# Dilated attention: softmax row sums of most steps moved from the scalar engine to the vector engine, and warm-up matmuls dropped from the step loop

A Trainium2 kernel in raw Bass, reviewed for correctness before it was run.

## The reference

~~~python
import math
import jax, jax.numpy as jnp
from jax import lax
import numpy as np
D_MODEL = 1024
BATCH = 1
SEQ = 512
DEPTH = 2
N_MIXERS = 2
EPS = 1e-6
POOL_WINDOWS = (2, 4, 8, 16)
N_POOL_GROUPS = len(POOL_WINDOWS)
POOL_GROUP_DIM = D_MODEL // N_POOL_GROUPS
HEAD_DIM = 64
N_HEADS = D_MODEL // HEAD_DIM
D_ATTN = N_HEADS * HEAD_DIM
ATTN_PATTERNS = ((128, 1), (512, 4), (2048, 16))
N_ATTN_GROUPS = len(ATTN_PATTERNS)
HEAD_GROUPS = tuple(N_HEADS // N_ATTN_GROUPS + (1 if g < N_HEADS % N_ATTN_GROUPS else 0) for g in range(N_ATTN_GROUPS))
ROPE_THETA = 10000.0
D_FF = -(-8 * D_MODEL // (3 * 256)) * 256
N_POOL_LAYERS = (DEPTH + 1) // 2
N_ATTN_LAYERS = DEPTH // 2
NEG_INF = -1e30
def rmsnorm(x, g):
    xf = x.astype(jnp.float32)
    y = xf * lax.rsqrt(jnp.mean(xf * xf, axis=-1, keepdims=True) + EPS)
    return (y * g.astype(jnp.float32)).astype(x.dtype)
def rope(t):
    S, hd = t.shape[1], t.shape[-1]
    inv_freq = 1.0 / (ROPE_THETA ** (jnp.arange(0, hd, 2, dtype=jnp.float32) / hd))
    ang = jnp.arange(S, dtype=jnp.float32)[:, None] * inv_freq[None, :]
    ang = jnp.concatenate([ang, ang], axis=-1)[None, :, None, :]
    tf = t.astype(jnp.float32)
    t1, t2 = tf[..., : hd // 2], tf[..., hd // 2 :]
    rot = jnp.concatenate([-t2, t1], axis=-1)
    return (tf * jnp.cos(ang) + rot * jnp.sin(ang)).astype(t.dtype)
def pool_mixer(h, w_in, w_group, scale, w_out):
    B, S, _ = h.shape
    u = jnp.einsum('bsd,de->bse', h, w_in).reshape(B, S, N_POOL_GROUPS, POOL_GROUP_DIM)
    cs = jnp.cumsum(u.astype(jnp.float32), axis=1)
    pos = jnp.arange(S)
    outs = []
    for g, w in enumerate(POOL_WINDOWS):
        c = cs[:, :, g]
        lag = jnp.pad(c, ((0, 0), (w, 0), (0, 0)))[:, :S]
        cnt = jnp.minimum(pos + 1, w).astype(jnp.float32)[None, :, None]
        outs.append((c - lag) / cnt - u[:, :, g].astype(jnp.float32))
    p = jnp.stack(outs, axis=2).astype(h.dtype)
    z = jnp.einsum('bsgc,gce->bsge', p, w_group).reshape(B, S, D_MODEL) * scale
    return jnp.einsum('bsd,de->bse', z, w_out)
def dilated_window_attention(q, k, v, window, dilation):
    B, S, H, hd = q.shape
    w = window // dilation
    L = S // dilation
    nb = -(-L // w)
    Lp = nb * w
    def to_blocks(t):
        t = t.reshape(B, L, dilation, H, hd)
        t = jnp.pad(t, ((0, 0), (0, Lp - L), (0, 0), (0, 0), (0, 0)))
        return t.reshape(B, nb, w, dilation, H, hd)
    qb, kb, vb = to_blocks(q), to_blocks(k), to_blocks(v)
    def with_prev(t):
        prev = jnp.concatenate([jnp.zeros_like(t[:, :1]), t[:, :-1]], axis=1)
        return jnp.concatenate([prev, t], axis=2)
    kc, vc = with_prev(kb), with_prev(vb)
    s = jnp.einsum('bnqrhd,bnkrhd->bnrhqk', qb, kc).astype(jnp.float32)
    qi = jnp.arange(w)[:, None]
    kj = jnp.arange(2 * w)[None, :]
    dist = w + qi - kj
    key_idx = jnp.arange(nb)[:, None, None] * w - w + kj[None]
    mask = (dist >= 0)[None] & (dist <= w)[None] & (key_idx >= 0)
    s = jnp.where(mask[None, :, None, None], s, NEG_INF)
    m = jnp.max(s, axis=-1, keepdims=True)
    e = jnp.exp(s - m)
    den = jnp.sum(e, axis=-1, keepdims=True)
    p = (e / den).astype(v.dtype)
    o = jnp.einsum('bnrhqk,bnkrhd->bnqrhd', p, vc)
    lse = (m + jnp.log(den))[..., 0]
    lse = jnp.transpose(lse, (0, 1, 4, 2, 3))
    o = o.reshape(B, Lp, dilation, H, hd)[:, :L].reshape(B, S, H, hd)
    lse = lse.reshape(B, Lp, dilation, H)[:, :L].reshape(B, S, H)
    return o, lse
def attn_mixer(h, w_qkv, w_out):
    B, S, _ = h.shape
    qkv = jnp.einsum('bsd,de->bse', h, w_qkv).reshape(B, S, 3, N_HEADS, HEAD_DIM)
    q = rope(qkv[:, :, 0]) * jnp.asarray(HEAD_DIM ** -0.5, dtype=h.dtype)
    k = rope(qkv[:, :, 1])
    v = qkv[:, :, 2]
    outs, lses = [], []
    start = 0
    for (window, dilation), n_g in zip(ATTN_PATTERNS, HEAD_GROUPS):
        sl = slice(start, start + n_g)
        o_g, lse_g = dilated_window_attention(q[:, :, sl], k[:, :, sl], v[:, :, sl], window, dilation)
        outs.append(o_g)
        lses.append(jax.nn.logsumexp(lse_g, axis=-1) - math.log(n_g))
        start += n_g
    alpha = jax.nn.softmax(jnp.stack(lses, axis=-1), axis=-1)
    merged = jnp.concatenate(
        [o_g * (N_ATTN_GROUPS * alpha[:, :, g]).astype(o_g.dtype)[:, :, None, None] for g, o_g in enumerate(outs)],
        axis=2,
    ).reshape(B, S, D_ATTN)
    return jnp.einsum('bse,ed->bsd', merged, w_out)
def swiglu(h, w_gate, w_up, w_down):
    g = jnp.einsum('bsd,df->bsf', h, w_gate)
    u = jnp.einsum('bsd,df->bsf', h, w_up)
    return jnp.einsum('bsf,fd->bsd', jax.nn.silu(g) * u, w_down)
def first_inputs(seed: int = 0) -> dict:
    key = jax.random.key(seed)
    ks = jax.random.split(key, 14)
    f32 = jnp.float32
    nrm = lambda k, shape, fan_in: jax.random.normal(k, shape, f32) * (fan_in ** -0.5)
    return {
        "x": jax.random.normal(ks[0], (BATCH, SEQ, D_MODEL), f32),
        "norm_mix": 1.0 + 0.05 * jax.random.normal(ks[1], (DEPTH, D_MODEL), f32),
        "norm_ffn": 1.0 + 0.05 * jax.random.normal(ks[2], (DEPTH, D_MODEL), f32),
        "norm_final": 1.0 + 0.05 * jax.random.normal(ks[3], (D_MODEL,), f32),
        "pool_w_in": nrm(ks[4], (N_POOL_LAYERS, D_MODEL, D_MODEL), D_MODEL),
        "pool_w_group": nrm(ks[5], (N_POOL_LAYERS, N_POOL_GROUPS, POOL_GROUP_DIM, POOL_GROUP_DIM), POOL_GROUP_DIM),
        "pool_scale": 1.0 + 0.1 * jax.random.normal(ks[6], (N_POOL_LAYERS, D_MODEL), f32),
        "pool_w_out": nrm(ks[7], (N_POOL_LAYERS, D_MODEL, D_MODEL), D_MODEL),
        "attn_w_qkv": nrm(ks[8], (N_ATTN_LAYERS, D_MODEL, 3 * D_ATTN), D_MODEL),
        "attn_w_out": nrm(ks[9], (N_ATTN_LAYERS, D_ATTN, D_MODEL), D_ATTN),
        "ffn_w_gate": nrm(ks[10], (DEPTH, D_MODEL, D_FF), D_MODEL),
        "ffn_w_up": nrm(ks[11], (DEPTH, D_MODEL, D_FF), D_MODEL),
        "ffn_w_down": nrm(ks[12], (DEPTH, D_FF, D_MODEL), D_FF),
    }
def first_block(x, norm_mix, norm_ffn, norm_final, pool_w_in, pool_w_group, pool_scale, pool_w_out,
              attn_w_qkv, attn_w_out, ffn_w_gate, ffn_w_up, ffn_w_down):
    for i in range(DEPTH):
        h = rmsnorm(x, norm_mix[i])
        j = i // N_MIXERS
        if i % N_MIXERS == 0:
            y = pool_mixer(h, pool_w_in[j], pool_w_group[j], pool_scale[j], pool_w_out[j])
        else:
            y = attn_mixer(h, attn_w_qkv[j], attn_w_out[j])
        x = x + y
        h = rmsnorm(x, norm_ffn[i])
        x = x + swiglu(h, ffn_w_gate[i], ffn_w_up[i], ffn_w_down[i])
    return rmsnorm(x, norm_final)
MIX_WIDTH = D_MODEL
SGU_CHUNK = 128
SGU_WIDTH = MIX_WIDTH // 2
SGU_GROUPS = 4
SGU_GROUP_DIM = SGU_WIDTH // SGU_GROUPS
ATT_WIDTH = MIX_WIDTH - SGU_WIDTH
ATT_HEAD_DIM = 64
ATT_HEADS = ATT_WIDTH // ATT_HEAD_DIM
IDX_HEADS = 4
IDX_HEAD_DIM = 64
TOPK_MAX = 256
ROPE_THETA_2 = 500000.0
ROPE_FRACTION = 4
D_FF_2 = 2816
Q_BLOCK = 128
RMS_EPS = 1e-6
N_MOD = 9
OFF_SGU_U = 0
OFF_SGU_V = OFF_SGU_U + SGU_WIDTH
OFF_Q = OFF_SGU_V + SGU_WIDTH
OFF_K = OFF_Q + ATT_WIDTH
OFF_V = OFF_K + ATT_WIDTH
OFF_IQ = OFF_V + ATT_WIDTH
OFF_IK = OFF_IQ + IDX_HEADS * IDX_HEAD_DIM
OFF_IW = OFF_IK + IDX_HEAD_DIM
PROJ_WIDTH = OFF_IW + IDX_HEADS
def rms_norm(x, g):
    xf = x.astype(jnp.float32)
    y = xf * lax.rsqrt(jnp.mean(xf * xf, axis=-1, keepdims=True) + RMS_EPS)
    return (y * g.astype(jnp.float32)).astype(x.dtype)
def modulate(h, shift, scale):
    return h * (1 + scale[:, None, :]) + shift[:, None, :]
def swiglu_2(h, w_in, w_out):
    g, u = jnp.split(h @ w_in, 2, axis=-1)
    return (jax.nn.silu(g) * u) @ w_out
def rope_tables(positions, rot_dim):
    inv_freq = ROPE_THETA_2 ** (-jnp.arange(0, rot_dim, 2, dtype=jnp.float32) / rot_dim)
    ang = positions.astype(jnp.float32)[..., None] * inv_freq
    return jnp.cos(ang)[:, :, None, :], jnp.sin(ang)[:, :, None, :]
def partial_rope(x, cos, sin):
    half = cos.shape[-1]
    rot = 2 * half
    xr = x[..., :rot].astype(jnp.float32)
    x1, x2 = xr[..., :half], xr[..., half:]
    out = jnp.concatenate([x1 * cos - x2 * sin, x2 * cos + x1 * sin], axis=-1).astype(x.dtype)
    return jnp.concatenate([out, x[..., rot:]], axis=-1)
def chunked_sgu(u, v, w_s, b_s):
    B, S, _ = u.shape
    n_chunk = S // SGU_CHUNK
    v = v.reshape(B, n_chunk, SGU_CHUNK, SGU_GROUPS, SGU_GROUP_DIM)
    causal = jnp.tril(jnp.ones((SGU_CHUNK, SGU_CHUNK), dtype=bool))
    w = jnp.where(causal[None], w_s, 0).astype(v.dtype)
    mixed = jnp.einsum('gts,bnsgc->bntgc', w, v) + b_s.T[None, None, :, :, None].astype(v.dtype)
    return u * mixed.reshape(B, S, SGU_WIDTH)
def dsa_attention(q, k, v, qi, ki, wi):
    B, S = q.shape[0], q.shape[1]
    top_k = min(TOPK_MAX, S // 4)
    n_blk = S // Q_BLOCK
    def to_blocks(a):
        return a.reshape((B, n_blk, Q_BLOCK) + a.shape[2:]).swapaxes(0, 1)
    t_blocks = jnp.arange(S, dtype=jnp.int32).reshape(n_blk, Q_BLOCK)
    key_pos = jnp.arange(S, dtype=jnp.int32)
    ki_f = ki.astype(jnp.float32)
    scale = ATT_HEAD_DIM ** -0.5
    def one_block(args):
        qb, qib, wib, tb = args
        logits = jax.nn.relu(jnp.einsum('bqhd,bsd->bqhs', qib.astype(jnp.float32), ki_f))
        score = jnp.einsum('bqh,bqhs->bqs', wib.astype(jnp.float32), logits)
        causal = key_pos[None, :] <= tb[:, None]
        score = jnp.where(causal[None], score, -jnp.inf)
        _, idx = lax.top_k(score, top_k)
        valid = idx <= tb[None, :, None]
        kg = jax.vmap(lambda kb, ib: kb[ib])(k, idx)
        vg = jax.vmap(lambda vb, ib: vb[ib])(v, idx)
        s = jnp.einsum('bqhd,bqkhd->bhqk', qb, kg).astype(jnp.float32) * scale
        s = jnp.where(valid[:, None], s, -jnp.inf)
        p = jax.nn.softmax(s, axis=-1).astype(vg.dtype)
        return jnp.einsum('bhqk,bqkhd->bqhd', p, vg)
    out = lax.map(one_block, (to_blocks(q), to_blocks(qi), to_blocks(wi), t_blocks))
    return out.swapaxes(0, 1).reshape(B, S, ATT_WIDTH)
def token_mix(h, cos, sin, w_in, sgu_w, sgu_b, w_out):
    B, S, _ = h.shape
    p = h @ w_in
    u = jax.nn.gelu(p[..., OFF_SGU_U:OFF_SGU_V], approximate=False)
    va = jax.nn.gelu(p[..., OFF_SGU_V:OFF_Q], approximate=False)
    a_out = chunked_sgu(u, va, sgu_w, sgu_b)
    q = partial_rope(p[..., OFF_Q:OFF_K].reshape(B, S, ATT_HEADS, ATT_HEAD_DIM), cos, sin)
    k = partial_rope(p[..., OFF_K:OFF_V].reshape(B, S, ATT_HEADS, ATT_HEAD_DIM), cos, sin)
    v = p[..., OFF_V:OFF_IQ].reshape(B, S, ATT_HEADS, ATT_HEAD_DIM)
    qi = partial_rope(p[..., OFF_IQ:OFF_IK].reshape(B, S, IDX_HEADS, IDX_HEAD_DIM), cos, sin)
    ki = partial_rope(p[..., OFF_IK:OFF_IW][:, :, None, :], cos, sin)[:, :, 0, :]
    wi = p[..., OFF_IW:PROJ_WIDTH]
    b_out = dsa_attention(q, k, v, qi, ki, wi)
    return jnp.concatenate([a_out, b_out], axis=-1) @ w_out
def second_inputs(seed: int = 0) -> dict:
    key = jax.random.key(seed)
    ks = jax.random.split(key, 24)
    f32 = jnp.float32
    L, D = DEPTH, D_MODEL
    def nrm(k, shape, scale):
        return jax.random.normal(k, shape, f32) * scale
    x = jax.random.normal(ks[0], (BATCH, SEQ, D), f32)
    c = jax.random.normal(ks[1], (BATCH, D), f32)
    positions = (jnp.arange(SEQ, dtype=jnp.int32)[None, :]
                 + jax.random.randint(ks[2], (BATCH, 1), 0, 4096, dtype=jnp.int32))
    return {
        "x": x,
        "c": c,
        "positions": positions,
        "ada_w": nrm(ks[3], (L, D, N_MOD * D), 0.5 * D ** -0.5),
        "ada_b": nrm(ks[4], (L, N_MOD * D), 0.01),
        "norm_ffn1": 1.0 + nrm(ks[5], (L, D), 0.02),
        "ffn1_w_in": nrm(ks[6], (L, D, 2 * D_FF_2), D ** -0.5),
        "ffn1_w_out": nrm(ks[7], (L, D_FF_2, D), D_FF_2 ** -0.5),
        "norm_mix": 1.0 + nrm(ks[8], (L, D), 0.02),
        "mix_w_in": nrm(ks[9], (L, D, PROJ_WIDTH), D ** -0.5),
        "sgu_w": nrm(ks[10], (L, SGU_GROUPS, SGU_CHUNK, SGU_CHUNK), SGU_CHUNK ** -0.5),
        "sgu_b": 1.0 + nrm(ks[11], (L, SGU_GROUPS, SGU_CHUNK), 0.02),
        "mix_w_out": nrm(ks[12], (L, MIX_WIDTH, D), MIX_WIDTH ** -0.5),
        "norm_ffn2": 1.0 + nrm(ks[13], (L, D), 0.02),
        "ffn2_w_in": nrm(ks[14], (L, D, 2 * D_FF_2), D ** -0.5),
        "ffn2_w_out": nrm(ks[15], (L, D_FF_2, D), D_FF_2 ** -0.5),
        "final_norm": 1.0 + nrm(ks[16], (D,), 0.02),
    }
def second_block(x, c, positions, ada_w, ada_b, norm_ffn1, ffn1_w_in, ffn1_w_out,
              norm_mix, mix_w_in, sgu_w, sgu_b, mix_w_out,
              norm_ffn2, ffn2_w_in, ffn2_w_out, final_norm):
    cos, sin = rope_tables(positions, ATT_HEAD_DIM // ROPE_FRACTION)
    cos, sin = cos.astype(x.dtype), sin.astype(x.dtype)
    c_act = jax.nn.silu(c)
    for l in range(DEPTH):
        mod = c_act @ ada_w[l] + ada_b[l]
        sh1, sc1, g1, sh2, sc2, g2, sh3, sc3, g3 = jnp.split(mod, N_MOD, axis=-1)
        h = modulate(rms_norm(x, norm_ffn1[l]), sh1, sc1)
        x = x + 0.5 * g1[:, None, :] * swiglu_2(h, ffn1_w_in[l], ffn1_w_out[l])
        h = modulate(rms_norm(x, norm_mix[l]), sh2, sc2)
        x = x + g2[:, None, :] * token_mix(h, cos, sin, mix_w_in[l], sgu_w[l], sgu_b[l], mix_w_out[l])
        h = modulate(rms_norm(x, norm_ffn2[l]), sh3, sc3)
        x = x + 0.5 * g3[:, None, :] * swiglu_2(h, ffn2_w_in[l], ffn2_w_out[l])
    return rms_norm(x, final_norm)
def setup_inputs(seed=0):
    out = dict(first_inputs(seed))
    for name, value in second_inputs(seed + 1).items():
        if name != "x":
            out[name + "_2"] = value
    return out
def reference(
    x, norm_mix, norm_ffn, norm_final, pool_w_in, pool_w_group, pool_scale, pool_w_out,
    attn_w_qkv, attn_w_out, ffn_w_gate, ffn_w_up, ffn_w_down, c_2, positions_2, ada_w_2,
    ada_b_2, norm_ffn1_2, ffn1_w_in_2, ffn1_w_out_2, norm_mix_2, mix_w_in_2, sgu_w_2, sgu_b_2,
    mix_w_out_2, norm_ffn2_2, ffn2_w_in_2, ffn2_w_out_2, final_norm_2,
):
    x = first_block(
        x, norm_mix, norm_ffn, norm_final, pool_w_in, pool_w_group, pool_scale, pool_w_out,
        attn_w_qkv, attn_w_out, ffn_w_gate, ffn_w_up, ffn_w_down,
    )
    return second_block(
        x, c_2, positions_2, ada_w_2, ada_b_2, norm_ffn1_2, ffn1_w_in_2, ffn1_w_out_2,
        norm_mix_2, mix_w_in_2, sgu_w_2, sgu_b_2, mix_w_out_2, norm_ffn2_2, ffn2_w_in_2,
        ffn2_w_out_2, final_norm_2,
    )
_drawn_inputs = setup_inputs
def setup_inputs(seed=0):
    import zlib
    import numpy as np
    out = dict(_drawn_inputs(seed))
    spreads = {}
    factors = {'ada_b_2': 3.999,
     'norm_ffn1_2': 8.0,
     'norm_mix_2': 6.584,
     'sgu_b_2': 8.0,
     'norm_ffn2_2': 8.0,
     'final_norm_2': 2.73}
    for name, (base, spread) in spreads.items():
        noise = np.random.default_rng([zlib.crc32(name.encode()), seed]).standard_normal(out[name].shape)
        drawn = base * np.exp(spread * noise) if base else spread * noise
        out[name] = __import__('jax').numpy.asarray(drawn.astype(out[name].dtype))
    for name, factor in factors.items():
        out[name] = (out[name] * factor).astype(out[name].dtype)
    return out
~~~

## The kernel before

This version passed the check below.

Parts that the change does not touch are left out, as marked.

~~~python
from contextlib import ExitStack
import numpy as np
import concourse.bass as bass
from concourse import mybir
P = 128
S = 512
D = 1024
KC = D // P
NB = S // P
DFF = 2816
NF = DFF // P
HD = 64
EPS = 1e-6
NEG = -1e30
TAKEN = -3e38
SLAB = 1024
RAW = 4
SPL = 2
POOL_LO = (10, 23)
BLOCKED = (2, 3, 4, 5)
F32 = mybir.dt.float32
FR = mybir.dt.float32r
I32 = mybir.dt.int32
ACT = mybir.ActivationFunctionType
ALU = mybir.AluOpType
AX_X = mybir.AxisListType.X
POOL_WINDOWS = (2, 4, 8, 16)
HEAD_GROUPS = ((0, 6), (6, 11), (11, 16))
TOPK = 128
SGU_GROUPS = 4
IDX_HEADS = 4
N_MOD = 9
ADA_GATE_UP = {0: 0, 1: 15}
ADA_DOWN = {0: range(10, 15), 1: range(25, 30), 2: range(30, 32), 3: range(32, 36)}
ADA_UNITS = 2 * N_MOD
OFF_U, OFF_VA, OFF_Q, OFF_K, OFF_V, OFF_IQ, OFF_IK, OFF_IW = 0, 512, 1024, 1536, 2048, 2560, 2816, 2880
VEC_ROWS = {}
# ... lines 38 to 42 left out
N_VEC = _at
TRI = [64 * b * (b + 1) for b in range(NB + 1)]
def constants():
# ... lines 46 to 59 left out
    ang = np.tile(ang, (4, 1)).astype(np.float64)
# ... lines 61 to 94 left out
def program(nc, x, norm_mix, norm_ffn, norm_final, pool_w_in, pool_w_group, pool_scale, pool_w_out,
# ... lines 96 to 98 left out
    with ExitStack() as ctx:
        arena_at = (nc.sbuf_base + 31) // 32 * 32
        ctx.enter_context(nc.sbuf_tensor("arena", [P, 212480 // 4], F32))
# ... lines 102 to 139 left out
        REG_END = reg + 2 * NF * S * 4
# ... lines 141 to 150 left out
        T_AT = reg + NF * S * 4
# ... lines 152 to 173 left out
        BF = mybir.dt.bfloat16
# ... lines 175 to 197 left out
        SCORE_AT = reg + (16 + 4 + 6 + 4 + 4) * S * 4
# ... lines 199 to 207 left out
        UT_AT = reg + (16 + 4 + 6) * S * 4
# ... lines 209 to 213 left out
        bank = [ctx.enter_context(nc.psum_tensor(f"bank{i}", [P, S], F32)) for i in range(8)]
        def sem(name):
            return ctx.enter_context(nc.semaphore(name))
# ... lines 217 to 257 left out
        s_dveT2 = sem("staged_tile_out_by_dve")
        s_rot = sem("rotated_tile_ready")
        s_roth = sem("rotated_hi_ready")
        s_postmm = sem("post_mm_done")
        s_post = sem("post_done")
        s_iw = sem("index_weights_mm")
        s_wi = sem("index_weights_ready")
        s_iwT = sem("index_weights_staged")
        s_tab = sem("rope_angle_ready")
        s_sin = sem("rope_table_ready")
        s_wtr = sem("sgu_w_transposed")
        s_wT = sem("sgu_w_ready")
        s_idxmm = sem("index_scores_mm")
        s_relu = sem("index_relu_ready")
        s_idx = sem("index_score_added")
        s_mask = sem("topk_mask_ready")
        s_sgumm = sem("sgu_mm_done")
        s_sgu = sem("sgu_out_ready")
        s_scmm = sem("scores_mm")
        s_masked = sem("scores_masked")
        s_exp = sem("exp_done")
        s_tr = sem("probs_transposed")
        s_pth = sem("probsT_hi_ready")
        s_pt = sem("probsT_ready")
        s_vn = sem("v_scaled_by_rstd")
        s_vh = sem("v_hi_ready")
        s_vl = sem("v_lo_ready")
        s_coefs = sem("block_coefs_repeated")
        s_coefs0 = sem("coefs_of_two_heads_repeated")
        s_pv = sem("pv_done")
        s_o = sem("o_out")
        s_ov = sem("o_out_by_vector")
        s_aw = sem("alpha_exponent_ready")
        s_ae = sem("alpha_exp_done")
        s_on = sem("o_scaled")
        s_otr = sem("coef_spread")
        s_ynat = sem("y_natural_ready")
        s_out = [sem(f"out_block{b}_stored") for b in range(NB)]
        s_gate = sem("gate_scaled_by_rstd")
        s_up = sem("up_scaled_by_rstd")
        s_wide = sem("rstd_in_sbuf")
        s_sumT = sem("head_sums_turned")
        s_sumA = sem("head_sums_in_token_order")
# ... lines 301 to 327 left out
        ROTATED = ("q", "k", "iq", "ik")
# ... lines 329 to 347 left out
        PRODUCT_LOAD = {0: 0, 3: 2, 5: 3}
        PRODUCT_SUM = {1: 1, 2: 2, 4: 3, 6: 4}
        SLOT_BACK = (3, 3, 3, 7, 4, 4, 4)
# ... lines 351 to 365 left out
        KEPT = [{2: "n5", 3: "n7", 4: "n8", 5: "n10"}[f] for f in BLOCKED]
        HT0 = {name: 8 * i for i, name in enumerate(["n5", "n6", "n7", "n8", "n9", "n10"])}
        SCALED_AFTER = {0: "n0", 1: "n1", 2: "n2", 3: "n3"}
        GAIN_ROW = {0: VEC_ROWS["norm_mix"], 1: VEC_ROWS["norm_ffn"], 2: VEC_ROWS["norm_mix"] + KC, 3: VEC_ROWS["norm_ffn"] + KC}
        X_BANKS = (2, 3, 4, 6)
# ... lines 371 to 377 left out
        SPREAD_BANKS = (6, 7, 4, 5)
        ON0 = [0, 9, 17]
        OUT_BANK = {"pool_out": 4, "out0": 0, "out1": 0, "out2": 0}
        STEP_BANKS = (0, 1, 6, 7)
        MIX_BANKS = (0, 1, 6)
        TILE_U = 15
        SGU_AT = {20: (0, 1), 22: (2, 3)}
        ROUNDS = {12: 1, 13: 1, 14: 2, 15: 3, 16: 3, 17: 2, 18: 2, 19: 2}
        LAST_ROUNDS = {20: 1, 21: 5, 22: 2}
        MIX_ROUNDS = range(0, 8)
        assert sum(ROUNDS.values()) == TOPK // 8 == sum(LAST_ROUNDS.values()) + len(MIX_ROUNDS)
        V0 = [0, 8, 12]
        ACT0 = {"pool": 0} | {f: 8 + NF * f for f in range(6)}
        A0 = []
        for pair_at in range(0, HEAD_GROUPS[0][1], 2):
            for h in (pair_at, pair_at + 1):
                A0.append((h, 0, [(4 * h, 0, 0, 0, P, 0), (4 * h + 1, P, 0, P, 2 * P, P)]))
            for h in (pair_at, pair_at + 1):
                A0.append((h, 3, [(4 * h + 2, 2 * P, P, 0, 2 * P, P), (4 * h + 3, 3 * P, 2 * P, 2 * P, 2 * P, P)]))
        for g in (1, 2):
            for h in range(*HEAD_GROUPS[g]):
                A0.append((h, 0, [(4 * h + r, r * P, r * P, r * P, P, (2 + g) * P) for r in range(4)]))
        LAST_STEP = {h: s for s, (h, _, _) in enumerate(A0)}
        DONE_AT = {s: h for h, s in LAST_STEP.items()}
        V_EARLY = 6
        V_STEP = {12: 6, 15: 7}
        DILATED = HEAD_GROUPS[0][1]
        O_VECTOR = (6, 8, 10, 12)
        ATT = [dict(nh=16, u0=0, h0=0, nu=len(A0), b=a1), dict(nh=8, u0=len(A0), h0=16 - len(O_VECTOR), p0=16, nu=32, b=a2),
               dict(nh=8, u0=len(A0) + 32, h0=24 - len(O_VECTOR), p0=48, nu=32, b=a2)]
        def o_count(h, by_vector):
            return sum((g in O_VECTOR) == by_vector for g in range(h + 1))
        def sum_col(n, u):
            at = 24 * n + u if u < 4 * DILATED else 48 + 40 * n + u - 4 * DILATED
            return a1["sums"][:, at:at + 1]
        def width(step):
            return sum(n for _, _, _, _, n, _ in step[2])
        def value_lo(c):
            return a1["vl"][:, c, :] if c < 2 else a1["vl_more"][:, c - 2, :]
        def by_class(ap):
            return ap.rearrange("p (j r) -> p r j", r=4)
        def classes(ap):
            return ap.rearrange("p (r j) -> p r j", r=4)
        AT0, DT0, a, d = {}, {}, 0, 0
        for name in N0:
            AT0[name], DT0[name] = a, d
            if name == "pool_in":
                a += 8
            elif name.startswith("ffn") and int(name[3:]) not in BLOCKED:
                a += NF
                d += NF
            elif name.startswith("proj"):
                a += sum(len(t) for _, t in (A1_GROUPS if name == "proj0" else A2_GROUPS))
        FILL, at = {}, 2
        for u in range(18):
            n = 2 if u < 6 else 1
            FILL[u] = range(at, at + n)
            at += n
        FILL_END = (range(at, at + 2), range(at + 2, 32))
        OUT_SPLIT = {u + 1: s // 8 + 2 for u in FILL for s in FILL[u] if s % 8 == 7 and s < 24}
        PART_AT = {u + 1: s // 4 for u in FILL for s in FILL[u] if s % 4 == 3}
        RING = []
# ... lines 440 to 443 left out
        RING_AT = {entry: i for i, entry in enumerate(RING)}
        def ring_bank(kind, n):
            return bank[2 + RING_AT[kind, n] % 2]
        INDEX_SLOTS = (7, 9, 11)
# ... lines 448 to 540 left out
        def _(pool):
# ... lines 542 to 552 left out
            def mix_tables(m):
                pool.wait_ge(s_used, N0[f"proj{m}"])
                if m == 0:
                    pool.wait_ge(s_adastep, 8 * ADA_GATE_UP[1])
                    pool.dma_start(a1["cos"][:], rope_c.rearrange("p (n s) -> p n s", s=S)).then_inc(s_phaseld, 16)
                    pool.dma_start(a1["masks"][:, 0:3 * P], masks_c[0, :, 0:3 * P]).then_inc(s_phaseld, 16)
                    for g in (1, 2):
                        pool.dma_start(a1["masks"][:, (2 + g) * P:(3 + g) * P], masks_c[g, :, 0:P]).then_inc(s_phaseld, 16)
                    return
                l = m - 1
# ... lines 563 to 606 left out
        PHASE_LD = [64, 64 + 64, 64 + 128]
        @block.scalar
        def _(act):
# ... lines 610 to 625 left out
            def square_chunk(q, k):
# ... lines 627 to 631 left out
                if k == 0:
                    if q and q != 5:
                        act.wait_ge(s_sd, nth(q - 1))
                    if q == 5:
                        act.wait_ge(s_alo, ACT0[1] + NF)
                    nc.scalar.activation(total, xT[:, 0, :], ACT.Square, scale=size).then_inc(s_sq, 1)
                else:
                    if k >= 3:
                        act.wait_ge(s_sum, sum_count(q, k - 2))
                    nc.scalar.activation(part, xT[:, k, :], ACT.Square, scale=size).then_inc(s_sq, 1)
            def gain_col(name, k):
                r = VEC_ROWS[name] + k
                return vec[:, r:r + 1]
            def gained_hi(q, k):
                act.wait_ge(s_x, 8 * q + k + 1)
                r = GAIN_ROW[q] + k
                nc.scalar.activation(h_hi[:, k, :], xT[:, k, :], ACT.Identity, scale=vec[:, r:r + 1]).then_inc(s_hhi, 1)
            def deviation(q):
                act.wait_ge(s_mean, q)
                if q == 2:
                    nc.scalar.activation(sd_turned[:, 0, :], bank[7][:, NB:2 * NB], ACT.Sqrt, bias=small[:, 65:66])
                nc.scalar.activation(sd4[:, 0, :], bank[7][:, 0:NB], ACT.Sqrt, bias=small[:, 65:66]).then_inc(s_sd, 1)
            def token_squares(b):
                act.wait_ge(s_xin[1], 16 * NB)
                link(nc.scalar.activation(row_squares[:, b, :], x_nat[:, b, :], ACT.Square, scale=D ** -0.5, accum_out=sd4[:, 3, b:b + 1]))
            def first_deviation():
                nc.scalar.activation(sd4[:, 0, :], sd4[:, 3, :], ACT.Sqrt, bias=small[:, 65:66]).then_inc(s_sd, 1)
            def root_table():
                nc.scalar.activation(scratch1[:], small[:, 65:66], ACT.Sqrt)
            def silu_table():
                nc.scalar.activation(scratch1[:], small[:, 65:66], ACT.Silu)
            def norm_tail(q, hname, shift):
# ... lines 664 to 667 left out
                else:
                    act.wait_ge(s_mean, nth(q) - 1)
                    nc.scalar.activation(sd4[:, 0, :], bank[7][:, 0:NB], ACT.Sqrt, bias=small[:, 65:66]).then_inc(s_sd, 1)
                if shift is not None and shift % 72 != 24:
                    silu_table()
                base = H0[hname]
                for k in range(KC):
# ... lines 675 to 678 left out
                    else:
                        if k == 0:
                            act.wait_ge(s_mod, 18 if shift < 72 else 36)
                        nc.scalar.activation(h_hi[:, k, :], src, ACT.Identity,
                                             bias=mod[:, shift + k:shift + k + 1]).then_inc(s_hhi, 1)
            def residual_squares(q, ks):
                for k in ks:
# ... lines 686 to 700 left out
            def blocked_ffn(f):
# ... lines 702 to 719 left out
                def sum_hi(x):
# ... lines 721 to 724 left out
                    for k in range(4):
                        add = shift_sums[:, l, which, k:k + 1] if x == 0 else mod[:, shift + 4 + k:shift + 5 + k]
                        nc.scalar.activation(s_tile[:, x, 0, k, :], sum_f[:, x, k, :], ACT.Identity, bias=add).then_inc(s_shi, 1)
                def body(p, i, last=False):
                    m, e, muls = n + 4 + 7 * p, 30 * o + 3 * p, 22 * o + 2 * (p + 1)
# ... lines 730 to 827 left out
            def out_rest(name, q_next):
# ... lines 829 to 831 left out
                for j in range(4):
# ... lines 833 to 837 left out
                    residual_squares(q_next, (2 * j + 1,))
            def project(m, groups, bufs):
                nb, at = N0[f"proj{m}"], AT0[f"proj{m}"]
                n, tile, staged = nb, 0, 0
# ... lines 842 to 850 left out
                for g, (slabs, tiles) in enumerate(groups + [(0, [])]):
# ... lines 852 to 881 left out
                    for kind, idx in turning:
# ... lines 883 to 887 left out
                        if kind == "v":
                            aux = bank[4 + (staged - len(turning) + turning.index((kind, idx))) % 2]
                            act.wait_ge(s_postmm, PO0[m] + staged - len(turning) + turning.index((kind, idx)) + 1)
                            nc.scalar.activation(bufs["vNh"][:, :, idx * P:(idx + 1) * P], aux[:].rearrange("p (b d) -> p b d", d=P),
                                                 ACT.Copy).then_inc(s_vh, 1)
# ... lines 893 to 933 left out
            def mix(m):
# ... lines 935 to 937 left out
                def probs_hi(u):
                    n = (u // 8 + 1) * P
                    act.wait_ge(s_tr, u0 + u + 1)
                    if u >= 3:
                        act.wait_ge(s_pv, t["p0"] + u - 2)
                    nc.scalar.activation(b_["PTh"][:, u % 3, 0:n], ring_bank("probs", u)[:, 0:n], ACT.Copy).then_inc(s_pth, 1)
                def repeat_coefs(b):
                    act.wait_ge(s_on, ON0[m] + 2 * b + 1)
# ... lines 946 to 962 left out
                for u in range(nu):
# ... lines 964 to 967 left out
                    nc.scalar.activation(b_["P"][:, u % 2, 0:n], bank[MIX_BANKS[u % 3]][:, 0:n], ACT.Exp, scale=-1.0,
                                         bias=b_["nmx"][:, u:u + 1], accum_out=b_["den"][:, u:u + 1]).then_inc(s_exp, 1)
                    if u:
                        probs_hi(u - 1)
# ... lines 972 to 985 left out
            def dilated_attention():
                nh, b_, n_steps = 16, a1, len(A0)
                act.wait_ge(s_postmm, 24)
                def split_v(c):
                    act.wait_ge(s_vn, c + 1)
                    nc.scalar.activation(h_hi[:, c, :], b_["vN"][:, c % 2, :], ACT.Copy).then_inc(s_vh, 1)
                def probs_hi(s):
                    h, at, _ = A0[s]
                    n = width(A0[s])
                    act.wait_ge(s_tr, s + 1)
                    if at == 0 and h >= 2:
                        act.wait_ge(s_pv, h - 1)
                    nc.scalar.activation(b_["PTh"][:, h % 2, at * P:at * P + n], bank[2 + s % 2][:, 0:n], ACT.Copy).then_inc(s_pth, 1)
                def o_out(h):
                    act.wait_ge(s_pv, h + 1)
                    dst = b_["oT"][HD * (h % 2):HD * (h % 2) + HD, h // 2, :]
                    src = bank[4 + h % 2][0:HD, :]
                    if h >= DILATED:
                        dst, src = dst.rearrange("p (j r) -> p j r", r=4), src.rearrange("p (r j) -> p j r", r=4)
                    nc.scalar.activation(dst, src, ACT.Copy).then_inc(s_o, 1)
                def repeat_coefs(n):
                    if n == 0:
                        act.wait_ge(s_on, 1)
                    if n >= 2:
                        act.wait_ge(s_otr, n - 1)
                    nc.scalar.activation(work[:, 2 + n % 2, :].rearrange("p (b h d) -> p b h d", h=2, d=HD),
                                         a1["fine"][:, 5, :, 2 * n:2 * n + 2].unsqueeze(3).to_broadcast([P, NB, 2, HD]), ACT.Copy)\
                        .then_inc(s_coefs0, 1)
                for s in range(n_steps):
                    if s in V_STEP:
                        split_v(V_STEP[s])
                    if s == 9:
                        split_hi(N0["out0"] + 1)
                    act.wait_ge(s_masked, s + 1)
                    if s >= 2:
                        act.wait_ge(s_tr, s - 1)
                    for u, _, _, off, n, _ in A0[s][2]:
                        ins = nc.scalar.activation(b_["P"][:, s % 2, off:off + n], bank[STEP_BANKS[s % 4]][:, off:off + n], ACT.Exp,
                                                   scale=-1.0, bias=sum_col(0, u), accum_out=sum_col(1, u))
                    ins.then_inc(s_exp, 1)
                    if s:
                        probs_hi(s - 1)
                    if s - 2 in DONE_AT and DONE_AT[s - 2] not in O_VECTOR:
                        o_out(DONE_AT[s - 2])
                probs_hi(n_steps - 1)
                act.wait_ge(s_sumT, 1)
                nc.scalar.activation(b_["sumsT"][0:20, :], bank[7][0:20, :], ACT.Copy).then_inc(s_sumA, 1)
                o_out(nh - 2)
                act.wait_ge(s_aw, 1)
                nc.scalar.activation(a1["fine"][:, 1], a1["fine"][:, 0], ACT.Exp).then_inc(s_ae, 1)
                o_out(nh - 1)
                for n in range(nh // 2 + 2):
                    if n < nh // 2:
                        repeat_coefs(n)
                    if n >= 2:
                        c = n - 2
                        act.wait_ge(s_on, c + 2)
                        nc.scalar.activation(a1["out_hi"][:, c, :], work[:, c % 2, :], ACT.Copy).then_inc(s_hhi, 1)
            act.dma_start(squares[:], squares_c.rearrange("p (n c) -> p n c", c=P)).then_inc(s_const, 16)
            act.dma_start(small[:], small_c).then_inc(s_const, 16)
# ... lines 1046 to 1078 left out
            for j in range(2):
                split_hi(nb + j + 2)
                for c in range(4 - 4 * j, 8 - 4 * j):
                    act.wait_ge(s_used, nb + j + 1)
                    r = VEC_ROWS["pool_scale"] + c
                    nc.scalar.activation(act_hi[:, c ^ 4, :], bank[c][:], ACT.Identity, scale=vec[:, r:r + 1]).then_inc(s_ahi, 1)
            out_phase("pool_out", 1)
            ffn(0, 2)
# ... lines 1087 to 1121 left out
            for b in range(NB):
                nc.scalar.activation(y_nat[:, b, 0:S], y_nat[:, b, 0:S], ACT.Identity, scale=sd4[:, 1, b:b + 1]).then_inc(s_ynat2, 1)
        @block.vector
        def _(dve):
            steps = [0]
            V = nc.vector
# ... lines 1128 to 1198 left out
            def blocked_ffn(f):
# ... lines 1200 to 1238 left out
                def body(p, i, last=False):
# ... lines 1240 to 1277 left out
                    times(3, 1, 1)
                def block(k0, q0):
                    return h_f[:, k0:k0 + 4, q0:q0 + 256]
                split_lo(n + 2)
                V.tensor_tensor(sum_f[:, 0], block(0, 256), block(4, 256), ALU.add).then_inc(s_ssum, 1)
                dve.wait_ge(s_ssum, 4 * o + 1)
                V.tensor_tensor(sum_f[:, 1], sum_f[:, 0], block(0, 0), ALU.subtract).then_inc(s_ssum, 1)
                split_lo(n + 3)
                weight_sum(0, 1, 0)
                product_lo(0, 0, 0)
                sum_lo(0)
                V.tensor_tensor(sum_f[:, 2], block(0, 0), block(0, 256), ALU.subtract).then_inc(s_ssum, 1)
                product_lo(0, 1, 0)
                dve.wait_ge(s_ssum, 4 * o + 2)
                V.tensor_tensor(sum_f[:, 3], block(4, 0), sum_f[:, 1], ALU.subtract).then_inc(s_ssum, 1)
                sum_lo(1)
                weight_sum(0, 2, 0)
# ... lines 1295 to 1307 left out
            def ffn(f, q_next, gate):
# ... lines 1309 to 1322 left out
                def ada_sum(done, turned, i=0):
                    dve.wait_ge(s_adastep, 8 * done + 8 + 8 * i)
                    V.transpose(turned, ada_acc[:]).then_inc(s_adaturn, 1)
                    dve.wait_ge(s_adaturn, done + 1 + i)
                    V.tensor_reduce(ada_cols[:], turned.rearrange("p (b r) -> p b r", r=32), AX_X, ALU.add).then_inc(s_adacols, 1)
                def ada_out(done, src, i=0):
                    dve.wait_ge(s_adamm, done + 1 + i)
# ... lines 1330 to 1458 left out
            def out_phase(name, q_next, gate):
# ... lines 1460 to 1472 left out
                add_square(q_next, 7)
            def rope_tables(m, step):
                pi = float(np.float32(3.1415925))
                r, ang, t, pos = (side["ang"][:, j, :] for j in range(4))
# ... lines 1477 to 1495 left out
                dve.wait_ge(s_tab, 2 * (m - 1) + j + 1)
            def project(m, groups, bufs):
                nb = N0[f"proj{m}"]
                n, post = nb, [0]
# ... lines 1500 to 1636 left out
            def keep_taken(bufs, b):
                V.tensor_scalar(bufs["masks"][:, 0, TRI[b]:TRI[b + 1]], bufs["score"][:, TRI[b]:TRI[b + 1]],
                                -2e38, NEG, ALU.is_gt, ALU.mult).then_inc(s_mask, 1)
            def topk_round(bufs, blocks):
                for b in blocks:
                    ins = V.max(bufs["m8"][:, b - 1, :], bufs["score"][:, TRI[b]:TRI[b + 1]])
                    steps[0] += 1
                    ins.then_inc(s_dve, 1)
                for n, b in enumerate(blocks):
                    dve.wait_ge(s_dve, steps[0] - len(blocks) + 1 + n)
                    w = bufs["score"][:, TRI[b]:TRI[b + 1]]
                    ins = V.match_replace(out=w, in_to_replace=bufs["m8"][:, b - 1, :], in_values=w, imm_value=TAKEN)
# ... lines 1649 to 1664 left out
            def mask_scores(m, u):
# ... lines 1666 to 1671 left out
                V.tensor_tensor_reduce(out=scores, in0=scores,
                                       in1=a2["masks"][:, 0, TRI[b]:TRI[b + 1]], scale=-(HD ** -0.5), scalar=3e38,
                                       op0=ALU.add, op1=ALU.min, accum_out=a2["nmx"][:, u:u + 1]).then_inc(s_masked, 1)
            def mix(m, gate):
                t = ATT[m]
# ... lines 1677 to 1683 left out
                def inverse_sums(b):
                    dve.wait_ge(s_exp, u0 + 8 * b + 8)
                    dens = bufs["den"][:, 8 * b:8 * b + 8]
                    V.reciprocal(dens, dens).then_inc(s_on, 1)
# ... lines 1688 to 1759 left out
            def mask_step(s):
                dve.wait_ge(s_scmm, s + 1)
                for u, _, _, off, n, mask in A0[s][2]:
                    scores = bank[STEP_BANKS[s % 4]][:, off:off + n]
                    ins = V.tensor_tensor_reduce(out=scores, in0=scores, in1=a1["masks"][:, mask:mask + n], scale=-(HD ** -0.5),
                                                 scalar=3e38, op0=ALU.add, op1=ALU.min, accum_out=sum_col(0, u))
                ins.then_inc(s_masked, 1)
            def dilated_attention():
                nh, bufs, n_steps = 16, a1, len(A0)
                def split_v(c):
                    dve.wait_ge(s_vh, c + 1)
                    V.tensor_tensor(h_lo[:, c, :], bufs["vN"][:, c % 2, :], h_hi[:, c, :].bitcast(F32), ALU.subtract).then_inc(s_vl, 1)
                def probs_lo(s):
                    h, at, _ = A0[s]
                    n = width(A0[s])
                    dve.wait_ge(s_pth, s + 1)
                    V.tensor_tensor(bufs["PTl"][:, h % 2, at * P:at * P + n], bank[2 + s % 2][:, 0:n],
                                    bufs["PTh"][:, h % 2, at * P:at * P + n].bitcast(F32), ALU.subtract).then_inc(s_pt, 1)
                def o_out(h):
                    dve.wait_ge(s_pv, h + 1)
                    V.tensor_copy(bufs["oT"][0:HD, h // 2, :].rearrange("p (j r) -> p j r", r=4),
                                  bank[4][0:HD, :].rearrange("p (r j) -> p j r", r=4)).then_inc(s_ov, 1)
                for s in range(n_steps):
                    if s in V_STEP:
                        split_v(V_STEP[s])
                    if s == 10:
                        split_lo(N0["out0"] + 1)
                    if s + 3 < n_steps:
                        mask_step(s + 3)
                    probs_lo(s)
                    if s - 1 in DONE_AT and DONE_AT[s - 1] in O_VECTOR:
                        o_out(DONE_AT[s - 1])
                F = bufs["fine"]
                share, coef, nmx, den = F[:, 2], F[:, 5], F[:, 6], F[:, 7]
                least, ex, wsum, tot = F[:, 4, :, 1:2], F[:, 1], F[:, 3, :, 0:3], F[:, 4, :, 0:1]
                third = 1.0 / len(HEAD_GROUPS)
                here, there = slice(0, DILATED), slice(DILATED, 16)
                def own(n):
                    return bufs["sums"][:, 24 * n:24 * n + 24].rearrange("p (h b) -> p b h", b=NB)
                def back(n):
                    return bank[1][:, 0:20 * NB].rearrange("p (b h) -> p b h", h=20)[:, :, 10 * n:10 * n + 10]
                dve.wait_ge(s_exp, n_steps)
                V.tensor_copy(nmx[:, :, here], own(0))
                link(V.tensor_scalar(den[:, :, here], own(1), third, None, ALU.mult))
                V.reciprocal(coef[:, :, here], den[:, :, here])
                dve.wait_ge(s_sumB, 1)
                link(V.tensor_copy(nmx[:, :, there], back(0)))
                link(V.tensor_reduce(least, nmx, AX_X, ALU.min))
                V.tensor_tensor(F[:, 0], least.to_broadcast([P, NB, 16]), nmx, ALU.subtract).then_inc(s_aw, 1)
                link(V.tensor_scalar(den[:, :, there], back(1), third, None, ALU.mult))
                V.tensor_tensor(share, den, small[:, 67:83].unsqueeze(1).to_broadcast([P, NB, 16]), ALU.mult)
                link(V.reciprocal(coef[:, :, there], den[:, :, there]))
                dve.wait_ge(s_ae, 1)
                link(V.tensor_tensor(ex, ex, share, ALU.mult))
                for g, (lo, hi) in enumerate(HEAD_GROUPS):
                    last = V.tensor_reduce(F[:, 3, :, g:g + 1], ex[:, :, lo:hi], AX_X, ALU.add)
                link(last)
                link(V.tensor_reduce(tot, wsum, AX_X, ALU.add))
                link(V.reciprocal(tot, tot))
                link(V.tensor_tensor(wsum, wsum, tot.to_broadcast([P, NB, 3]), ALU.mult))
                for g, (lo, hi) in enumerate(HEAD_GROUPS):
                    last = V.tensor_tensor(coef[:, :, lo:hi], coef[:, :, lo:hi],
                                           F[:, 3, :, g:g + 1].to_broadcast([P, NB, hi - lo]), ALU.mult)
                last.then_inc(s_on, 1)
                base = H0["attn0"]
                for n in range(nh // 2 + 1):
                    if n < nh // 2:
                        dve.wait_ge(s_otr, n + 1)
                        dve.wait_ge(s_o, o_count(2 * n + 1, False))
                        if n == 0:
                            dve.wait_ge(s_ov, len(O_VECTOR))
                        if n >= 2:
                            dve.wait_ge(s_hlo, base + n - 1)
                        V.tensor_tensor(work[:, n % 2, :], bufs["oT"][:, n, :], bank[SPREAD_BANKS[n % 4]][:], ALU.mult)\
                            .then_inc(s_on, 1)
                    if n:
                        c = n - 1
                        dve.wait_ge(s_hhi, base + c + 1)
                        V.tensor_tensor(a1["out_lo"][:, c, :], work[:, (n - 1) % 2, :], a1["out_hi"][:, c, :].bitcast(F32),
                                        ALU.subtract).then_inc(s_hlo, 1)
            V.memset(ones[:], 1.0 / D).then_inc(s_ones, 1)
# ... lines 1841 to 1944 left out
        def _(pe):
            T = nc.tensor
# ... lines 1947 to 1980 left out
            def half_pair(nb, half, banks, mh, ml, ready=None, i=0, midway=None):
# ... lines 1982 to 1994 left out
                ins.then_inc(s_used, 1)
            def keep_warm(n, dst=4):
                for _ in range(n):
                    T.matmul(bank[dst][:, 0:2 * P], ones_r[:], turn_hi[:].rearrange("p n c -> p (n c)"), start=True, stop=True)
# ... lines 1999 to 2084 left out
            def ffn(f, hname):
# ... lines 2086 to 2119 left out
                else:
                    body(0, False, True)
                    body(1, True)
                    with pe.Fori(2, NF // 2) as i:
                        body(i, True)
                def down(half, kk, i=0, loop=False, signal=False, step=2):
                    n = nb + 44 + 11 * half + kk
                    hi, lo = slab(n, 512)
                    pe.wait_ge(s_lo, n + 1 + step * i)
                    if half == 0:
                        pe.wait_ge(s_alo, aa + 2 * kk + 2 + 2 * step * i)
                    for c in range(4):
                        if f < 2 and half == 0 and kk == 0 and c == 3:
# ... lines 2133 to 2190 left out
            free_x = {"pool_out": 8, "out0": 24, "out1": 56, "out2": 80}
            def project(m, groups, bufs, hname):
                nb, at = N0[f"proj{m}"], AT0[f"proj{m}"]
                n, post, tiles_done = nb, [0], 0
# ... lines 2195 to 2301 left out
            def scores(m, u):
                b, j = u // 8, u % 8 // 2
                if u >= 2:
                    pe.wait_ge(s_exp, ATT[m]["u0"] + u - 1)
                q, k = slice(b * P, (b + 1) * P), slice(0, (b + 1) * P)
                for n, (a, c) in enumerate((("qTh", "kTh"), ("qTh", "kTl"), ("qTl", "kTh"))):
                    for x in range(2):
# ... lines 2309 to 2311 left out
                        if n == 2:
                            ins.then_inc(s_scmm, 1)
            def first_part(m, step):
                i, c, j = step // 8, step // 4 % 2, step % 4
                n = N0[f"out{m}"] + i
# ... lines 2317 to 2333 left out
            def mix(m):
# ... lines 2335 to 2363 left out
                for u in range(nu):
                    for step in FILL.get(u, ()):
                        first_part(m, step)
                    pe.wait_ge(s_exp, u0 + u + 1)
                    if u == 0:
                        pe.wait_ge(s_actT, AT0[f"out{m}"])
# ... lines 2370 to 2387 left out
            def out_rest(m):
                nb, end = N0[f"out{m}"] + 4, ATT[m]["u0"] + ATT[m]["nu"]
                pe.wait_ge(s_pt, end)
                pe.wait_ge(s_exp, end)
                for i in range(4):
                    if i >= 2:
# ... lines 2394 to 2405 left out
            def step_scores(s):
                if s >= 4:
                    pe.wait_ge(s_exp, s - 2)
                j, blocks = A0[s][0] // 2, A0[s][2]
                for i, (_, q, k, off, n, _) in enumerate(blocks):
                    for t, (a, c) in enumerate((("qTh", "kTh"), ("qTh", "kTl"), ("qTl", "kTh"))):
                        for x in (0, 1):
                            r = slice(HD * x, HD * x + HD)
                            ins = T.matmul(bank[STEP_BANKS[(s + x) % 4]][:, off:off + n], a1[a][r, j, q:q + P],
                                           a1[c][r, j, k:k + n], start=t == 0, stop=t == 2)
                            if i == len(blocks) - 1 and t == 2:
                                ins.then_inc(s_scmm, 1)
            def dilated_attention():
                nh, bufs, n_steps = 16, a1, len(A0)
                pe.wait_ge(s_actT, AT0["out0"])
                def values(h):
                    c = h // 2
                    pe.wait_ge(s_pt, LAST_STEP[h] + 1)
                    if h == 0:
                        pe.wait_ge(s_post, 24)
                    vh, vl = (bufs["vh"][:, c, :], value_lo(c)) if c < V_EARLY else (h_hi[:, c, :], h_lo[:, c, :])
                    if c >= V_EARLY:
                        pe.wait_ge(s_vl, c - V_EARLY + 1)
                    if h >= 2 and h - 2 in O_VECTOR:
                        pe.wait_ge(s_ov, o_count(h - 2, True))
                    elif h >= 2:
                        pe.wait_ge(s_o, o_count(h - 2, False))
                    for k in (0, 2, 1, 3):
                        v = slice(k * P + HD * (h % 2), k * P + HD * (h % 2) + HD)
                        if h < DILATED:
                            dst, pt, fresh = slice(k * P, min(k + 2, NB) * P), slice(2 * k * P, min(2 * k + 2, 7) * P), k == 0
                        else:
                            dst, pt, fresh = slice(k * P, (k + 1) * P), slice(k * P, (k + 1) * P), True
                        ins = mm3(bank[4 + h % 2][0:HD, dst], vh[:, v], vl[:, v],
                                  bufs["PTh"][:, h % 2, pt], bufs["PTl"][:, h % 2, pt], fresh, h >= DILATED or k == NB - 1)
                    ins.then_inc(s_pv, 1)
                for s in range(n_steps):
                    if s >= 2:
                        pe.wait_ge(s_pt, s - 1)
                    keep_warm({0: 6, 2: 6, 3: 4, 6: 6, 7: 6, 9: 6, 11: 6}.get(s, 0), 2 + s % 2)
                    pe.wait_ge(s_exp, s + 1)
                    for k in range(width(A0[s]) // P):
                        ins = T.transpose(bank[2 + s % 2][:, k * P:(k + 1) * P], bufs["P"][:, s % 2, k * P:(k + 1) * P], ident)
                    ins.then_inc(s_tr, 1)
                    if s == n_steps - 1:
                        for r in range(4):
                            ins = T.transpose(bank[7][0:20, r::4], bufs["sums"][:, 48 + r::4], ident)
                        ins.then_inc(s_sumT, 1)
                    if s % 2 and s + 3 < n_steps:
                        step_scores(s + 3)
                    if s - 1 in DONE_AT:
                        values(DONE_AT[s - 1])
                pe.wait_ge(s_sumA, 1)
                for b in range(NB):
                    ins = T.transpose(bank[1][:, 20 * b:20 * b + 20], bufs["sumsT"][0:20, b * P:(b + 1) * P], ident[0:20, 0:20])
                ins.then_inc(s_sumB, 1)
                values(nh - 1)
                keep_warm(22, 0)
                for n in range(4):
                    spread_pair(n)
            def spread_pair(n):
                pe.wait_ge(s_coefs0, n + 1)
                if n < 4:
                    if n == 0:
                        pe.wait_ge(s_ov, len(O_VECTOR))
                    pe.wait_ge(s_o, o_count((12, 12, 14, 15)[n], False))
                else:
# ... lines 2473 to 2554 left out
_INS = ['x', 'norm_mix', 'norm_ffn', 'norm_final', 'pool_w_in', 'pool_w_group', 'pool_scale', 'pool_w_out',
# ... lines 2556 to 2558 left out
_CONSTS = ['squares', 'rope', 'masks', 'small']
def kernel(**inputs):
# ... lines 2561 to 2567 left out
    for name in _INS + _CONSTS:
        a = _np.ascontiguousarray(inputs[name] if name in inputs else consts[name])
        arrays[f"in_{name}_dram"] = a
        args.append(nc.dram_tensor(f"in_{name}_dram", a.shape, _mybir.dt.from_np(a.dtype), kind="ExternalInput").ap())
    out = nc.dram_tensor("out_0_dram", (1, S, D), F32, kind="ExternalOutput").ap()
# ... lines 2573 to 2576 left out
~~~

## The change

The exponentials of the dilated attention no longer use the scalar engine's accumulator output, except in the last two steps. The vector engine instead sums each step's probabilities with `tensor_reduce`, one instruction for all blocks of equal width, and writes the same columns of `sums` as before. A new semaphore, `s_rowsum`, protects the two-slot `P` buffer and publishes the sums to their readers. The `keep_warm` matmuls inside the step loop are removed, since they only filled time on the tensor engine.

~~~diff
--- before.py
+++ after.py
@@ -275,8 +275,9 @@
         s_sgu = sem("sgu_out_ready")
         s_scmm = sem("scores_mm")
         s_masked = sem("scores_masked")
         s_exp = sem("exp_done")
+        s_rowsum = sem("row_sums_of_a_step_ready")
         s_tr = sem("probs_transposed")
         s_pth = sem("probsT_hi_ready")
         s_pt = sem("probsT_ready")
         s_vn = sem("v_scaled_by_rstd")
@@ -409,8 +410,20 @@
             return sum((g in O_VECTOR) == by_vector for g in range(h + 1))
         def sum_col(n, u):
             at = 24 * n + u if u < 4 * DILATED else 48 + 40 * n + u - 4 * DILATED
             return a1["sums"][:, at:at + 1]
+        SUMS_BY_ACT = len(A0) - 2
+        def row_sums(step):
+            blocks = step[2]
+            if blocks[0][4] == blocks[1][4]:
+                groups = [blocks]
+            else:
+                groups = [[block] for block in blocks]
+            for group in groups:
+                u, _, _, off, n, _ = group[0]
+                c = len(group)
+                at = 24 + u if u < 4 * DILATED else 48 + 40 + u - 4 * DILATED
+                yield (a1["sums"][:, at:at + c], off, n, c)
         def width(step):
             return sum(n for _, _, _, _, n, _ in step[2])
         def value_lo(c):
             return a1["vl"][:, c, :] if c < 2 else a1["vl_more"][:, c - 2, :]
@@ -1018,11 +1031,17 @@
                         split_hi(N0["out0"] + 1)
                     act.wait_ge(s_masked, s + 1)
                     if s >= 2:
                         act.wait_ge(s_tr, s - 1)
+                        if s - 2 < SUMS_BY_ACT:
+                            act.wait_ge(s_rowsum, s - 1)
                     for u, _, _, off, n, _ in A0[s][2]:
-                        ins = nc.scalar.activation(b_["P"][:, s % 2, off:off + n], bank[STEP_BANKS[s % 4]][:, off:off + n], ACT.Exp,
-                                                   scale=-1.0, bias=sum_col(0, u), accum_out=sum_col(1, u))
+                        if s < SUMS_BY_ACT:
+                            ins = nc.scalar.activation(b_["P"][:, s % 2, off:off + n], bank[STEP_BANKS[s % 4]][:, off:off + n], ACT.Exp,
+                                                       scale=-1.0, bias=sum_col(0, u))
+                        else:
+                            ins = nc.scalar.activation(b_["P"][:, s % 2, off:off + n], bank[STEP_BANKS[s % 4]][:, off:off + n], ACT.Exp,
+                                                       scale=-1.0, bias=sum_col(0, u), accum_out=sum_col(1, u))
                     ins.then_inc(s_exp, 1)
                     if s:
                         probs_hi(s - 1)
                     if s - 2 in DONE_AT and DONE_AT[s - 2] not in O_VECTOR:
@@ -1785,8 +1804,14 @@
                     if s == 10:
                         split_lo(N0["out0"] + 1)
                     if s + 3 < n_steps:
                         mask_step(s + 3)
+                    if s < SUMS_BY_ACT:
+                        dve.wait_ge(s_exp, s + 1)
+                        for dst, off, n, c in row_sums(A0[s]):
+                            ins = V.tensor_reduce(dst, a1["P"][:, s % 2, off:off + c * n].rearrange("p (c n) -> p c n", n=n),
+                                                  AX_X, ALU.add)
+                        ins.then_inc(s_rowsum, 1)
                     probs_lo(s)
                     if s - 1 in DONE_AT and DONE_AT[s - 1] in O_VECTOR:
                         o_out(DONE_AT[s - 1])
                 F = bufs["fine"]
@@ -1798,8 +1823,9 @@
                     return bufs["sums"][:, 24 * n:24 * n + 24].rearrange("p (h b) -> p b h", b=NB)
                 def back(n):
                     return bank[1][:, 0:20 * NB].rearrange("p (b h) -> p b h", h=20)[:, :, 10 * n:10 * n + 10]
                 dve.wait_ge(s_exp, n_steps)
+                dve.wait_ge(s_rowsum, SUMS_BY_ACT)
                 V.tensor_copy(nmx[:, :, here], own(0))
                 link(V.tensor_scalar(den[:, :, here], own(1), third, None, ALU.mult))
                 V.reciprocal(coef[:, :, here], den[:, :, here])
                 dve.wait_ge(s_sumB, 1)
@@ -2441,14 +2467,14 @@
                     ins.then_inc(s_pv, 1)
                 for s in range(n_steps):
                     if s >= 2:
                         pe.wait_ge(s_pt, s - 1)
-                    keep_warm({0: 6, 2: 6, 3: 4, 6: 6, 7: 6, 9: 6, 11: 6}.get(s, 0), 2 + s % 2)
                     pe.wait_ge(s_exp, s + 1)
                     for k in range(width(A0[s]) // P):
                         ins = T.transpose(bank[2 + s % 2][:, k * P:(k + 1) * P], bufs["P"][:, s % 2, k * P:(k + 1) * P], ident)
                     ins.then_inc(s_tr, 1)
                     if s == n_steps - 1:
+                        pe.wait_ge(s_rowsum, SUMS_BY_ACT)
                         for r in range(4):
                             ins = T.transpose(bank[7][0:20, r::4], bufs["sums"][:, 48 + r::4], ident)
                         ins.then_inc(s_sumT, 1)
                     if s % 2 and s + 3 < n_steps:
~~~

## The check

The check is the build for the chip, then a run in the instruction-level simulator with its race detector on. The run must end, and the outputs must be finite and agree with the reference within bounds. The ways it can end:

A. it passes
B. a data race: two accesses to the same memory (SBUF, PSUM or DRAM) that nothing orders, a PSUM bank conflict among them
C. a semaphore race: a wait that different increments can meet, or an increment or clear that is not ordered with a wait and can change what the wait sees
D. deadlock or hang: instructions wait on each other for ever, whether the build finds the cycle, the simulator stops, or the run times out
E. NaN or inf turns up in an output or on the way
F. wrong values: finite, but they differ from the reference by more than the check allows
G. a read of memory that was never written or still holds another tile's data, or an access out of bounds
H. the build refuses the kernel: no space, an operand or instruction that the hardware rules do not allow, or a check of the builder such as low-precision accumulation
I. the chip stops the program with an error

## The review, before the run

**Step counts.** Group 0 gives 3 pairs × 4 = 12 steps and heads 6 to 15 give 10, so `n_steps` is 22 and `SUMS_BY_ACT` is 20. Despite its name, it is the number of steps the vector engine sums, 0 to 19. Steps 20 and 21 keep `accum_out`.

**Columns and shapes.**
- A group-0 first step has widths 128 and 256, so it is split into two reduces of `c = 1` at `24 + u`.
- A group-0 second step has blocks at offsets 0 and 256, both 256 wide, with `u` = 4h+2 and 4h+3. One reduce with `c = 2` covers contiguous columns.
- A dilated step has four 128-wide blocks at `r*P` with `u` = 4h+r. One reduce with `c = 4` goes to `88 + u - 24`.
- These match `sum_col(1, u)`. The last vector-written column is 119, and the ACT steps write 120 to 127, so there is no overlap.
- `rearrange("p (c n) -> p c n", n=n)` with a `[P, c]` output has the same form as the existing `ada_cols` reduce.

**P, slot `s % 2`.** ACT writes it; PE transposes and DVE sums it. Read after write is ordered by `dve.wait_ge(s_exp, s + 1)`. The next write, at step s, waits for `s_tr >= s - 1` and `act.wait_ge(s_rowsum, s - 1)`. The reduce of step s-2 is increment number s-1, so the count is exact. The guard `s - 2 < SUMS_BY_ACT` holds for every s from 2 to 21. Later reuse of this memory is ordered behind exp 20 and 21, which themselves follow reduces 18 and 19.

**sums.** DVE writes after exp s, the instruction that wrote these columns before, so earlier owners of the memory remain ordered. PE transposes columns 48 to 127 after `s_exp >= 22` and `pe.wait_ge(s_rowsum, SUMS_BY_ACT)`. DVE reads `own(1)` after `dve.wait_ge(s_rowsum, SUMS_BY_ACT)`, so the same-engine read has a wait too. `s_rowsum` has one producer and 20 increments. A first step's earlier reduce has no increment of its own, but the following one on the same in-order engine signals, as in `mask_step`.

**Deadlock, the place that deserves the least trust.** ACT step s now waits for DVE iteration s-2, where before it needed only the mask made in iteration s-3.
- Before its reduce, DVE iteration s-2 runs `mask_step(s + 1)`. Its scores come at the latest from PE iteration s-2, which needs exp s-2.
- PE iteration s-3 ends with `values(DONE_AT[s-4])`, which needs `probs_lo(s-4)` and `o_out` from ACT iteration s-4 or earlier, or a vector `o_out` from DVE iteration s-5.
- DVE iteration s-3 ends with `probs_lo(s-3)`, whose hi half is made in ACT iteration s-2, and possibly a vector `o_out`, which needs PE iteration s-3.
- `split_v(6)` in DVE iteration 12 needs ACT iteration 12, and reduce 12 gates ACT step 14. `split_lo` in iteration 10 follows `split_hi` in ACT iteration 9.
- Every edge points to work before ACT step s. At the start, reduce 0 needs exp 0 and `mask_step(3)`, and steps 0 and 1 have no `s_rowsum` wait. At the end, reduce 19 does not need PE iteration 21.

**Removed `keep_warm`.** Those matmuls wrote banks 2 and 3 and signalled nothing. Steps 1, 4 and 5 already transposed without them. Each transpose overwrites the columns that `probs_hi` reads, so no data or written-bit depends on them. `s_pt >= s - 1` still protects the bank.

**Numerics.** `P` is split into hi and lo only after its transpose, and the transpose uses the same `ident` as `sums`, so fp32 is the consistent reading. The sum changes only in order, about 1e-7 relative. A flipped top-k choice downstream is conceivable but unlikely. The Trainium skill's page on VectorE says `tensor_reduce` runs at 1×, which affects speed only.

**Resources.** One more semaphore is needed; the left-out declarations hide the total. No memory is added.

Chances: A 0.93, B 0.02, C 0.005, D 0.015, E 0.003, F 0.01, G 0.005, H 0.01, I 0.002.

Forecast: A

## The result

The version passed the check. It also gave the right result on a Trainium2 chip.

## Which parts matter

Each of these was run through the same check:

- the change without its part at lines 1022 to 1024 (from `for u, _, _, off, n, _ in A0[s][2]:`) of the kernel before: failed with a data race ("RaceCondition: Single-core race (core 0) / READ(probs_103) without proper synchronization with prior op WRITE(probs_103) which is Activation instruction #283, but this READ is only synchronized with Activation instructions through #279. / Prior Instruction I-1765 : ACT Activation wait:S[probs_transposed]>=1 out=[dt.float32@probs_103_set:[[1024, 128], [1, 256]], dt.float32@a1_sums_114_set+26:[[128, 128], [1, 1]]] in=[dt.float32@bank6_set:[[512, 128], [1, 256]], dt.float32@a1_sums_114_set+2:[[128, 128], [1, 1]], -1, 0] func=ActivationFunctionType.Exp ")
- the change without its part at lines 1789 to 1789 (from `probs_lo(s)`) of the kernel before: deadlocked ("DeadlockException: Deadlock detected! / simulate(): machine quiescent with 28 timeline(s) still parked — deadlock: /   core 0 I-1024: parked on SemWait { wait: SyncWait { sync_type: semaphore, id: 176, ant_name: Some("pv_done"), wait_mode: sem_ge_imm, wait_value: Some(16), wait_reg: None }, receive_overhead_ns: 8 }")

## Why

**The P slots are the place that mattered.** ACT writes `b_["P"][:, s % 2, ...]`, PE transposes it, and DVE now reads it as well. The reduce of step s follows the exps through `dve.wait_ge(s_exp, s + 1)`. The write of the slot at step s follows the reduce of step s-2 through `act.wait_ge(s_rowsum, s - 1)`, since that reduce is increment number s-1.

The run without the part at lines 1022 to 1024 shows what that wait does. The part has the new wait just before the `for` and the change of the loop body. The instruction printed writes `a1_sums` at +26 = 24 + 2, with its bias at +2 and its scores in bank 6. That is block u = 2, the first exp of step 2. It carries only `wait:S[probs_transposed]>=1`.

ACT issues two exps in step 0, two in step 1, `probs_hi(0)`, and then this exp. If #283 is this one, #279 is the last exp of step 0. The reader ordered through #279 is therefore one of the two reduces of step 0. PE's transpose of step 0 cannot be the reader, because the write waits for it.

Waiting for `s - 2` instead of `s - 1` would reopen the same race (not run).

**Progress.** In code order, ACT's waiter stands before the exps of step 2 and needs `s_rowsum` at 1. The holder is the reduce in DVE iteration 0, which needs exp 0, `mask_step(3)`, and nothing from ACT step 2 or later. The same distance holds at every later step.

Without the part at line 1789 none of the new reduces exists, so nothing increments `s_rowsum`. ACT stops at step 2, and PE then stops in iteration 2 at `pe.wait_ge(s_exp, s + 1)`. The first `values` call comes in PE iteration 3, so `pv_done` gets no increment from this loop. The printed waiter on `pv_done` at 16 is thus downstream; its own line is not located here.

**Counts.** There are 22 steps, of which 0 to 19 are summed by DVE, giving 20 increments. The highest ACT wait is 20, at step 21. With `SUMS_BY_ACT` at 20 the guard `if s - 2 < SUMS_BY_ACT` is always true. Any smaller value would need the guard, or ACT would wait for increments that never come (not run).

**Readers of `sums`.** PE's transposes and DVE's `own(1)` each wait for `s_rowsum` at 20. By the code both are already ordered by `s_exp` at 22, because the exps of step 21 follow ACT's own wait for 20. The two explicit waits state that order locally; leaving either out was not run.

**Values.** `row_sums` writes columns 24 to 47 for undilated heads and 88 to 119 for the dilated steps it covers. ACT fills 120 to 127. Unequal blocks of 128 and 256 get two reduces, and equal blocks get one with `c` of 2 or 4. Passing `c = 2` with `n = 128` for the unequal pair would leave the last 128 columns out of the second sum (not run). The tool text confirms that `P` and `sums` are float32.

**Not settled.** The first cut removes the wait and puts `accum_out` back at the same time, and it stopped on `P`, so it does not show what double writing of the sums alone would do. Removing `keep_warm` was tested only as part of the whole. No figure shows the numerical margin or the speed.

## On a chip

A same-engine read after a write is not safe on the chip by program order alone: the Trainium skill's page on VectorE reports stale reads of a [P,1] statistic from `tensor_reduce` by the next Vector instruction when no semaphore separates them. Here `dve.wait_ge(s_rowsum, SUMS_BY_ACT)` separates the reduces from `own(1)`, and the version also gave the right result on a Trainium2 chip. No timing is shown, so the effect of dropping the warm-up matmuls on the tensor engine's clock stays open.

## The review in hindsight

The forecast was right. The deciding step was "The reduce of step s-2 is increment number s-1, so the count is exact", together with naming the third party on the slot: "ACT writes it; PE transposes and DVE sums it". The first cut run fails on that slot, at the exp of step 2.

The deadlock paragraph, named as least trusted, also holds: its rule that every edge points to work before ACT step s agrees with the pass. The hang without the reduces comes from the missing increments, not from a cycle.

Its reading of `P` as fp32 was an inference, and the race text confirms it with `dt.float32@probs_103`.

One thing could have been sharper. The review lists the PE and DVE waits for `s_rowsum` at 20 as what orders the readers, without noting that ACT step 21 already waits for 20 before the exps that bring `s_exp` to 22. That is an omission without consequence, not an error.

## What to carry to other kernels

When an engine becomes a new reader of a rotating buffer, the writer must be ordered after that reader too, for example by a wait on it or through a chain of other waits; the existing wait on the older reader does not by itself cover it. Write the wait's value as a count: which increment belongs to the use that last held this slot. Then check that the producer of those increments, placed in code order, needs nothing from the waiter's own step or later, and that it makes as many increments as the highest wait asks for.
